# A change to a kernel

A Trainium2 kernel in Tile for eight cores. Each change is traced through the code before it is run; then its result is given, and at the end why.

## The inputs

From the reference program:

~~~python
D_MODEL = 1024
BATCH = 1
SEQ = 128
DEPTH = 1
DEC_BATCH = 1
DEC_SEQ = 2048
PAST_LEN = 128
GRID_W = 64
EPS = 1e-6
A_WIDTH = D_MODEL // 2
A_HEADS = 4
A_DV = A_WIDTH // A_HEADS
A_KWIDTH = A_WIDTH // 2
A_DK = A_KWIDTH // A_HEADS
A_RANK = 16
A_TAU = 16.0
A_CHUNK = 64
B_WIDTH = D_MODEL // 4
B_KSIZE = 31
C_WIDTH = D_MODEL // 4
C_HEADS = 4
C_HEAD_DIM = C_WIDTH // C_HEADS
C_CHUNK = 128
MIX_WIDTH = A_WIDTH + B_WIDTH + C_WIDTH
D_FF = 4 * D_MODEL
N_MOD = 6
IN_SPLITS = (
    A_KWIDTH,
    2 * A_KWIDTH,
    2 * A_KWIDTH + A_WIDTH,
    2 * A_KWIDTH + 2 * A_WIDTH,
    2 * A_KWIDTH + 2 * A_WIDTH + 2 * A_RANK,
    2 * A_KWIDTH + 2 * A_WIDTH + 2 * A_RANK + 2 * B_WIDTH,
)
IN_WIDTH = 2 * A_KWIDTH + 2 * A_WIDTH + 2 * A_RANK + 2 * B_WIDTH + 2 * C_WIDTH
kernel_name = "hybrid_gla_conformer_gmlp_diffusion_step"
_drawn_inputs = setup_float32
def setup_float32(seed: int = 0) -> dict:
    key = jax.random.key(0)
    ks = jax.random.split(key, 32)
    f32 = jnp.float32
    L = DEPTH
    def nrm(k, shape, scale):
        return jax.random.normal(k, shape, f32) * scale
    return {
        "x_prompt": nrm(ks[0], (BATCH, SEQ, D_MODEL), 1.0),
        "x_sample": nrm(ks[1], (DEC_BATCH, DEC_SEQ, D_MODEL), 1.0),
        "c": nrm(ks[2], (DEC_BATCH, D_MODEL), 1.0),
        "state_gla": nrm(ks[3], (DEC_BATCH, DEPTH, 2, A_HEADS, A_DK, A_DV), 1.0),
        "c_ctx": nrm(ks[4], (D_MODEL,), 1.0),
        "w_mod": nrm(ks[5], (L, D_MODEL, N_MOD * D_MODEL), 0.5 * D_MODEL ** -0.5),
        "b_mod": nrm(ks[6], (L, N_MOD * D_MODEL), 0.05),
        "norm1_g": 1.0 + nrm(ks[7], (L, D_MODEL), 0.05),
        "w_in": nrm(ks[8], (L, D_MODEL, IN_WIDTH), D_MODEL ** -0.5),
        "w_a_gate": nrm(ks[9], (L, 2, A_RANK, A_KWIDTH), A_RANK ** -0.5),
        "b_a_gate": nrm(ks[10], (L, 2, A_KWIDTH), 0.5),
        "a_norm_g": 1.0 + nrm(ks[11], (L, A_DV), 0.05),
        "w_dw": nrm(ks[12], (L, B_KSIZE, 1, B_WIDTH), B_KSIZE ** -0.5),
        "b_ln_g": 1.0 + nrm(ks[13], (L, B_WIDTH), 0.05),
        "b_ln_b": nrm(ks[14], (L, B_WIDTH), 0.05),
        "c_ln_g": 1.0 + nrm(ks[15], (L, C_WIDTH), 0.05),
        "c_ln_b": nrm(ks[16], (L, C_WIDTH), 0.05),
        "w_s": nrm(ks[17], (L, C_HEADS, C_CHUNK, C_CHUNK), C_CHUNK ** -0.5),
        "b_s": 1.0 + nrm(ks[18], (L, C_HEADS, C_CHUNK), 0.1),
        "w_out": nrm(ks[19], (L, MIX_WIDTH, D_MODEL), MIX_WIDTH ** -0.5),
        "norm2_g": 1.0 + nrm(ks[20], (L, D_MODEL), 0.05),
        "w_ff1": nrm(ks[21], (L, D_MODEL, D_FF), D_MODEL ** -0.5),
        "w_ff2": nrm(ks[22], (L, D_FF, D_MODEL), D_FF ** -0.5),
        "final_g": 1.0 + nrm(ks[23], (D_MODEL,), 0.05),
    }
def setup_float32(seed=0):
    import zlib
    import numpy as np
    out = dict(_drawn_inputs(seed))
    spreads = {}
    factors = {'state_gla': 8.0,
     'a_norm_g': 6.779,
     'b_ln_g': 8.0,
     'b_ln_b': 8.0,
     'c_ln_g': 8.0,
     'c_ln_b': 8.0,
     'b_s': 5.139,
     'norm2_g': 4.658}
    for name, (base, spread) in spreads.items():
        noise = np.random.default_rng([zlib.crc32(name.encode()), seed]).standard_normal(out[name].shape)
        drawn = base * np.exp(spread * noise) if base else spread * noise
        out[name] = __import__('jax').numpy.asarray(drawn.astype(out[name].dtype))
    for name, factor in factors.items():
        out[name] = (out[name] * factor).astype(out[name].dtype)
    return out
def setup_inputs():
    return {k: jnp.asarray(v).astype(jnp.bfloat16) for k, v in setup_float32(0).items()}
~~~

## The kernel

This version passes the check below. Parts that the changes do not touch are left out, as marked.

~~~python
import concourse.bass as bass
from concourse import mybir
BF = mybir.dt.bfloat16
F32 = mybir.dt.float32
AF = mybir.ActivationFunctionType
ALU = mybir.AluOpType
EPS = 1e-6
ALL = [list(range(8))]
def input_shard_spec():
    return {"x_sample": (None, ("core_a", "core_b", "hbm"), None)}
def kernel(tc, ins, outs):
    nc = tc.nc
    PE, ACT, DVE, POOL, SP = nc.tensor, nc.scalar, nc.vector, nc.gpsimd, nc.sync
    pid = nc.partition_id()
    y_prompt, y_sample, new_state = outs
    W_IN, W_OUT, W_F1 = 0, 41984, 41984 + 16384
    SYNC = mybir.DependencyInfo(mybir.DependencyClass.Sync, mybir.DependencyReason.DATA)
    def after(later, earlier, why):
        tc.add_manual_dep(later.ins, earlier.ins.name, SYNC, reason=why)
    with (
        tc.tile_pool(name="wp", bufs=1) as wp,
        tc.tile_pool(name="keep", bufs=1) as kp,
        tc.psum_pool(name="ps", bufs=8) as pp,
    ):
        def ps(shape, dtype=F32, name="ps"):
            return pp.tile(shape, dtype, name=name, tag="ps")
        def kt(shape, dtype, name):
            return kp.tile(shape, dtype, name=name, tag=name)
        mixer = tc.tile_pool(name="mixer", bufs=1)
        mp = mixer.__enter__()
        def mt(shape, dtype, name, bufs=None, tag=None):
            tag = tag or name
            return mp.tile(shape, dtype, name=name, tag=tag) if bufs is None else mp.tile(
                shape, dtype, name=name, tag=tag, bufs=bufs)
        def rstd(out, in_):
            ACT.activation(out=out, in_=in_, func=AF.Ln, bias=epsc[0:out.shape[0], :])
            ACT.activation(out=out, in_=out, func=AF.Exp, scale=-0.5)
# ... lines 38 to 42 left out
        DEPTH = 2
        gate = []
        def load(out, in_):
            d = SP.dma_start(out=out, in_=in_)
            if len(stream) >= DEPTH:
                after(d, stream[-DEPTH], "at most two weight loads in flight")
            elif gate:
                after(d, gate[0], "weights behind the first exchange")
            stream.append(d)
        xs = [mt([128, 1024], BF, f"x{i}") for i in range(3)]
        xo = mt([16, 1024], BF, "xo")
        vst = mt([96, 128], BF, "vst")
        wm1 = mt([128, 8, 256], BF, "wm1")
        wm2 = wp.tile([128, 8, 512], BF, name="wm2", offset=W_F1 + 16384)
        wmod = ins["w_mod"][0].rearrange("(k p) n -> p k n", p=128)
# ... lines 58 to 66 left out
        assert off == 93
        def vload(eng, key):
            src = ins[key]
            full = src[:] if len(src.shape) == 1 else src[:].flatten()
            n = 1
            for s in src.shape:
                n *= s
            eng.dma_start(out=vst[voff[key]:voff[key] + n // 128, :], in_=full.rearrange("(r p) -> r p", p=128))
# ... lines 75 to 79 left out
        SP.dma_start(out=wm1[:], in_=wmod[:, :, bass.ds(pid * 256, 256)])
        SP.dma_start(out=xs[0][:], in_=xsrc[0, 0:128, :])
        SP.dma_start(out=xs[1][:], in_=xsrc[0, 128:256, :])
        SP.dma_start(out=xs[2][:], in_=ins["x_prompt"][0])
        SP.dma_start(out=xo[:], in_=ins["x_prompt"][0, bass.ds(pid * 16, 16), :])
        for key in vkeys[2:]:
            vload(SP, key)
        ident = kt([128, 128], BF, "ident")
        POOL.memset(ident[:], 1.0)
        POOL.affine_select(out=ident[:], in_=ident[:], compare_op=ALU.is_equal, fill=0.0, base=0,
                           pattern=[[-1, 128]], channel_multiplier=1)
        def vec(key, i=0, n=1):
            return vT[:, voff[key] + i:voff[key] + i + n]
        vT = kt([128, 96], F32, "vT")
        warm = ps([128, 128])
        def keep_warm(n):
            for _ in range(n):
                PE.matmul(warm[:], ident[:], ident[:], start=True, stop=True)
# ... lines 98 to 104 left out
        DVE.tensor_single_scalar(out=chalf[:], in_=cps[:], scalar=0.5, op=ALU.mult)
        scT = mt([128, 2, 8], BF, "scT")
        DVE.scalar_tensor_tensor(out=scT[:].rearrange("p a b -> p (a b)"), in0=cth[:], scalar=1.0, in1=chalf[:],
                                 op0=ALU.add, op1=ALU.mult)
        def modpart(wm, n, name):
            mps = ps([2, n])
            for k in range(8):
                PE.matmul(mps[:], scT[:, :, k], wm[:, k, :], start=(k == 0), stop=(k == 7))
            mine = mt([2, n], BF, "mine" + name)
            gate.append(DVE.tensor_copy(out=mine[:], in_=mps[:]))
            every = mt([2, 8, n], BF, "every1", tag="evs") if name == "1" else wp.tile(
                [2, 8, n], BF, name="every2", offset=W_F1 + 16384 + 8192)
            with tc.collective(replica_groups=ALL, shared_outs=[every[:]], sems=1) as cc:
                (recv,) = cc.sems
                inc = cc.remote_dma_broadcast_einops(every[:], mine[:], remote_sem=recv, repeat="R p f -> S p R f")
                cc.wait_inc(recv, inc, acquire=[every[:]])
            return every
        def modT(every, n, base, name):
            nch = 8 * n // 128
            tps = ps([128, nch, 2])
            ev = every[:].rearrange("p r (h c) -> p (r h) c", c=128)
            for i in range(nch):
                PE.matmul(tps[:, i, :], ev[:, i, :], ident[0:2, 0:2], start=True, stop=True)
            t = kt([128, 2, nch], F32, "mod" + name)
            for w in range(2):
                DVE.tensor_tensor(out=t[:, w, :], in0=tps[:, :, w], in1=vec("b_mod", base, nch), op=ALU.add)
            return t
        ev1 = modpart(wm1, 256, "1")
        win = ins["w_in"][0].rearrange("(k p) n -> p k n", p=128)
        groups = {"lrglu": (1536, 2080), "k": (256, 512), "v": (512, 1024), "q": (0, 256),
                  "g": (1024, 1536), "uv": (2080, 2592)}
        wi = {}
        o = W_IN
        for g, (a, b) in groups.items():
            kk = 8 if b - a == 256 else 4
            wi[g] = []
            for h in range(8 // kk):
                t = wp.tile([128, kk, b - a], BF, name=f"wi_{g}{h}", offset=o)
                o += kk * (b - a) * 2
                wi[g].append(t)
        def load_win(g):
            a, b = groups[g]
            for h, t in enumerate(wi[g]):
                kk = t.shape[1]
                load(t[:], win[:, h * kk:(h + 1) * kk, a:b])
        def W(g, k, a, b):
            kk = wi[g][0].shape[1]
            return wi[g][k // kk][:, k % kk, a:b]
        load_win("lrglu")
        load_win("k")
        wg = mt([33, 512], BF, "wg")
        POOL.memset(wg[:], 0.0)
        SP.dma_start(out=wg[0:16, 0:256], in_=ins["w_a_gate"][0, 0])
        SP.dma_start(out=wg[16:32, 256:512], in_=ins["w_a_gate"][0, 1])
        SP.dma_start(out=wg[32:33, :], in_=ins["b_a_gate"][:].flatten().rearrange("(o n) -> o n", o=1))
        wdr = mt([8, 8, 4, 32], BF, "wdr")
        POOL.memset(wdr[:], 0.0)
        wds = ins["w_dw"][0].rearrange("t o (g c) -> t (o g) c", c=32)
        for t in range(4):
            n = 8 if t < 3 else 7
            SP.dma_start(out=wdr[0:n, :, t, :], in_=wds[t::4])
        load_win("v")
        for h in range(2):
            load(wm2[:, 4 * h:4 * h + 4, :], wmod[:, 4 * h:4 * h + 4, bass.ds(2048 + pid * 512, 512)])
        load_win("q")
        wsr = mt([128, 4, 128], BF, "wsr")
        SP.dma_start(out=wsr[:], in_=ins["w_s"][0].rearrange("h p q -> p h q"))
        bsb = mt([128, 2, 128], BF, "bsb")
        for g in range(2):
            SP.dma_start(out=bsb[g * 64:(g + 1) * 64], in_=ins["b_s"][0].rearrange("(ct g) p -> g ct p", g=2)[g]
                         .partition_broadcast(64))
        load_win("g")
        lng = mt([128, 256], BF, "lng")
        lnb = mt([128, 256], BF, "lnb")
        SP.dma_start(out=lng[:], in_=ins["c_ln_g"][0].partition_broadcast(128))
        SP.dma_start(out=lnb[:], in_=ins["c_ln_b"][0].partition_broadcast(128))
        s0 = mt([128, 4, 128], BF, "s0")
        sg = ins["state_gla"][0, 0].rearrange("z (hp g) d v -> z hp g d v", g=2)
        for z in range(2):
            for hp in range(2):
                SP.dma_start(out=s0[:, z * 2 + hp, :], in_=sg[z, hp].rearrange("g d v -> (g d) v"))
        load_win("uv")
        wo = []
        for q in range(4):
            t = wp.tile([128, 2, 1024], BF, name=f"wo{q}", offset=W_OUT + q * 4096)
            load(t[:], ins["w_out"][0].rearrange("(k p) n -> p k n", p=128)[:, 2 * q:2 * q + 2, :])
            wo.append(t)
        f1 = []
        f1s = ins["w_ff1"][0].rearrange("(k p) n -> p k n", p=128)
        def load_f1(j):
            base = W_F1 + j * 16384 if j < 3 else W_IN
            for q in range(4):
                t = wp.tile([128, 8, 256], BF, name=f"f1_{j}{q}", offset=base + q * 4096)
                c0 = j * 1024 + q * 256
                load(t[:], f1s[:, :, c0:c0 + 256])
                f1.append(t)
# ... lines 201 to 203 left out
        POOL.affine_select(out=msk[:, 0, :], in_=msk[:, 0, :], compare_op=ALU.is_ge, fill=0.0, base=0,
                           pattern=[[1, 128]], channel_multiplier=-1)
        POOL.affine_select(out=msk[:, 1, :], in_=msk[:, 1, :], compare_op=ALU.is_ge, fill=0.0, base=0,
                           pattern=[[-1, 128]], channel_multiplier=1)
        half = mt([128, 2], BF, "half")
        POOL.memset(half[:], 1.0 / 16)
        POOL.affine_select(out=half[:, 0:1], in_=half[:, 0:1], compare_op=ALU.is_ge, fill=0.0, base=63,
                           pattern=[[0, 1]], channel_multiplier=-1)
        POOL.affine_select(out=half[:, 1:2], in_=half[:, 1:2], compare_op=ALU.is_ge, fill=0.0, base=-64,
                           pattern=[[0, 1]], channel_multiplier=1)
        half32 = mt([128, 2], F32, "half32")
        DVE.tensor_copy(out=half32[:], in_=half[:])
# ... lines 216 to 226 left out
        DVE.tensor_tensor(out=cen_d[:], in0=ident[:], in1=cen_o[:], op=ALU.add)
        ones_d = kt([128, 128], BF, "ones_d")
# ... lines 229 to 234 left out
        DVE.tensor_copy(out=mcore[:], in_=cmpt[:, :, bass.ds(7 - pid, 8)])
        msko = mt([128, 2, 16], BF, "msko")
        DVE.tensor_copy(out=msko[:], in_=msk[:, :, bass.ds(pid * 16, 16)])
        vps = ps([128, 96], BF)
        PE.transpose(vps[:, 0:93], vst[0:93, :], ident[0:93, 0:93])
        DVE.tensor_copy(out=vT[:, 0:93], in_=vps[:, 0:93])
# ... lines 241 to 251 left out
        xh = mt([128, 8, 384], BF, "xh")
# ... lines 253 to 264 left out
        for k in range(8):
# ... lines 266 to 270 left out
            else:
                ACT.activation(out=hT[:, k, 272:400], in_=xh[:, k, 256:384], func=AF.Identity,
                               scale=A1[:, 1, k:k + 1], bias=m1[:, 1, k:k + 1])
        DVE.tensor_copy(out=hT[:, :, 0:16], in_=hT[:, :, bass.ds(272 + pid * 16, 16)])
        def zT(grp, c0, n=128, a=16, b=400):
            p = ps([n, b - a])
            for k in range(8):
                PE.matmul(p[:], W(grp, k, c0, c0 + n), hT[:, k, a:b], start=(k == 0), stop=(k == 7))
            return p
        mod32 = mt([128, 32], BF, "mod32")
        DVE.tensor_tensor(out=mod32[:], in0=ident[:, 0:32], in1=ident[:, 32:64], op=ALU.add)
        for g in range(2, 4):
            DVE.tensor_tensor(out=mod32[:], in0=mod32[:], in1=ident[:, 32 * g:32 * g + 32], op=ALU.add)
        cwp = ps([128, 8, 8])
        for g in range(8):
            PE.matmul(cwp[:, g, :], wdr[:, g].rearrange("q t c -> q (t c)"), ident[0:8, 0:8], start=True, stop=True)
        cw = mt([128, 8, 8], BF, "cw")
        DVE.tensor_single_scalar(out=cw[:], in_=cwp[:], scalar=0.5, op=ALU.mult)
        dgw = wp.tile([128, 8, 8, 32], BF, name="dgw", offset=W_F1 + 2 * 16384)
        for g in range(8):
            POOL.tensor_tensor(out=dgw[:, g], in0=mod32[:].unsqueeze(1).to_broadcast([128, 8, 32]),
                               in1=cw[:, g].unsqueeze(2).to_broadcast([128, 8, 32]), op=ALU.mult)
        xcpad = mt([128, 2, 476], BF, "xcpad")
        POOL.memset(xcpad[:], 0.0)
        xcp = mt([128, 2, 158], BF, "xcp")
        POOL.memset(xcp[:], 0.0)
        ths = []
        for ct in range(2):
            pb = zT("lrglu", 32 + 256 + ct * 128)
            th = mt([128, 384], BF, "th", bufs=2)
            ACT.activation(out=th[:], in_=pb[:], func=AF.Tanh, scale=0.5)
            ths.append(th)
        lrT = mt([33, 384], BF, "lrT")
        POOL.memset(lrT[32:33, :], 1.0)
        p = zT("lrglu", 0, 32)
        ACT.copy(out=lrT[0:32, :], in_=p[:])
        for ct in range(2):
            th = ths[ct]
            pa = zT("lrglu", 32 + ct * 128)
            rowsv = xcpad[:, ct, 0:470].rearrange("p (r s) -> p r s", s=94)[:, 0:4, 15:79]
            DVE.scalar_tensor_tensor(out=rowsv, in0=th[:, 0:256].rearrange("p (r s) -> p r s", s=64), scalar=1.0,
                                     in1=pa[:, 0:256].rearrange("p (r s) -> p r s", s=64), op0=ALU.add, op1=ALU.mult)
            DVE.scalar_tensor_tensor(out=xcp[:, ct, 15:143], in0=th[:, 256:384], scalar=1.0, in1=pa[:, 256:384],
                                     op0=ALU.add, op1=ALU.mult)
            DVE.tensor_copy(out=xcpad[:, ct, 376:422], in_=xcp[:, ct, bass.ds(pid * 16, 46)])
        xim = wp.tile([128, 8, 472], BF, name="xim", offset=W_F1 + 2 * 16384 + 4096)
        xcd = nc.dram_tensor("xcd", (8, 32, 476), BF)
        SP.dma_start(out=xcd[:].rearrange("(a g) c l -> (g c) a l", a=2), in_=xcpad[:])
        for t in range(4):
            SP.dma_start(out=xim[t * 32:(t + 1) * 32], in_=xcd[:, :, t:t + 472].rearrange("g c l -> c g l"))
        nc.scalar.preload_act_table_set("natural_log_exp_and_others")
        la = []
        for c in range(3):
            lp = ps([128, 512])
            PE.matmul(lp[:], lrT[:, c * 128:(c + 1) * 128], wg[:], start=True, stop=True)
            lx = mt([128, 512], F32, "lx", bufs=2)
            ACT.activation(out=lx[:], in_=lp[:], func=AF.Abs)
            ACT.activation(out=lx[:], in_=lx[:], func=AF.Exp, scale=-1.0)
            ACT.activation(out=lx[:], in_=lx[:], func=AF.Ln, bias=1.0)
# ... lines 330 to 337 left out
        for c in range(3):
# ... lines 339 to 342 left out
            t = mt([128, 512], BF, f"vN{c}")
            DVE.tensor_copy(out=t[:], in_=p[:])
            vN.append(t)
        xT = kt([128, 8, 272], BF, "xT")
        for k in range(8):
            tp = ps([128, 272], BF)
            PE.transpose(tp[:, 0:16], xo[:, k * 128:(k + 1) * 128], ident[0:16, 0:16])
            for i in range(2):
                PE.transpose(tp[:, 16 + i * 128:16 + (i + 1) * 128], xs[i][:, k * 128:(k + 1) * 128], ident[:])
            DVE.tensor_copy(out=xT[:, k, :], in_=tp[:])
        et = mt([128, 3, 4, 2], F32, "et")
        tot = ps([128, 3, 4, 2])
        bps = []
        for c in range(3):
            bp = ps([128, 4, 128])
            for zh in range(4):
                PE.matmul(bp[:, zh, :], la[c][:, zh * 128:(zh + 1) * 128], tri[:, zh // 2, :], start=True, stop=True)
            for zh in range(4):
                PE.matmul(tot[:, c, zh, :], la[c][:, zh * 128:(zh + 1) * 128], half[:], start=True, stop=True)
# ... lines 362 to 380 left out
        D = mt([128, 2, 4], F32, "D")
# ... lines 382 to 384 left out
        for hp in range(2):
            p = zT("q", hp * 128, 128, 0, 272)
            ACT.mul(out=qT[:, hp, :], in_=p[:], mul=0.125)
        def sums(c):
            ke = mt([128, 4, 128], BF, "ke", bufs=2)
            for zh in range(4):
                DVE.tensor_scalar(out=ke[:, zh, :], in0=kd[c][:, zh, :], scalar1=es[:, c, zh:zh + 1], scalar2=None,
                                  op0=ALU.mult)
            kp_ = ps([128, 4, 128], BF)
            for zh in range(4):
                PE.transpose(kp_[:, zh, :], ke[:, zh, :], ident[:])
            kn = mt([128, 4, 128], BF, "kn", bufs=2)
            (DVE.tensor_copy if c % 2 else ACT.copy)(out=kn[:], in_=kp_[:])
            kv = ps([128, 4, 128])
            for zh in range(4):
                for g in range(2):
                    h = 2 * (zh % 2) + g
                    PE.matmul(kv[g * 64:g * 64 + 64, zh, :], kn[:, zh, g * 64:g * 64 + 64],
                              vN[c][:, h * 128:(h + 1) * 128], start=True, stop=True)
            return kv
        msg = mt([128, 4, 129], BF, "msg")
        A0s = mt([128, 4, 128], F32, "A0s", tag="x0")
        kv0, kv1 = sums(0), sums(1)
        kvs = (kv0, kv1)
        for z in range(2):
            near, far = z, 1 - z
            ACT.copy(out=A0s[:, 2 * z:2 * z + 2, :], in_=kvs[near][:, 2 * z:2 * z + 2, :])
            for zh in range(2 * z, 2 * z + 2):
                DVE.scalar_tensor_tensor(out=msg[:, zh, 0:128], in0=A0s[:, zh, :], scalar=et[:, far, zh, 1 - z:2 - z],
                                         in1=kvs[far][:, zh, :], op0=ALU.mult, op1=ALU.add)
        DVE.tensor_tensor(out=msg[:, :, 128], in0=D[:, 0, :], in1=D[:, 1, :], op=ALU.mult)
# ... lines 416 to 418 left out
            inc = cc.remote_dma_broadcast_einops(evs[:], msg[:].rearrange("p a b -> p (a b)"), remote_sem=recv,
                                                 repeat="R p f -> S p R f")
            cc.wait_inc(recv, inc, acquire=[evs[:]])
        ev2 = modpart(wm2, 512, "2")
        kv2 = sums(2)
        Ap = mt([128, 4, 128], BF, "Ap", tag="x1")
        ACT.copy(out=Ap[:], in_=kv2[:])
        ns = new_state[0, 0].rearrange("z (hp g) d v -> z hp g d v", g=2)
        qd = []
        for c in range(3):
            ep = mt([128, 4, 128], BF, "ep", bufs=2)
            ACT.activation(out=ep[:], in_=bps[c][:], func=AF.Exp)
            n = 16 if c == 2 else 128
            q0 = 0 if c == 2 else 16 + c * 128
            tq = mt([128, 4, n], BF, f"qd{c}")
            for z in range(2):
                e = ep[:, 2 * z:2 * z + 2, bass.ds(pid * 16, 16)] if c == 2 else ep[:, 2 * z:2 * z + 2, :]
                DVE.tensor_tensor(out=tq[:, 2 * z:2 * z + 2, :], in0=e, in1=qT[:, :, q0:q0 + n], op=ALU.mult)
            qd.append(tq)
        for z in range(2):
            for hp in range(2):
                SP.dma_start(out=ns[z, hp].rearrange("g d v -> (g d) v"), in_=Ap[:, z * 2 + hp, :])
        nc.scalar.preload_act_table_set("gelu_apprx_tanh_and_others")
        mixT = kt([128, 8, 272], BF, "mixT")
        ybf = mt([128, 2, 272], BF, "ybf")
        def conv(ct):
            yp = ps([128, 5, 64])
            for q in range(8):
                for g in range(4):
                    xr = xim[:, 4 * ct + g, 0:470].rearrange("p (r s) -> p r s", s=94)[:, :, 4 * q:4 * q + 64]
                    PE.matmul(yp[32 * g:32 * g + 32], dgw[:, 4 * ct + g, q, :], xr, start=(q == 0), stop=(q == 7))
            ypf = yp[:].rearrange("p a b -> p (a b)")
            ACT.copy(out=ybf[:, ct, 16:272], in_=ypf[:, 0:256])
            ACT.copy(out=ybf[:, ct, 0:16], in_=ypf[:, 256:272])
        han = mt([128, 1], F32, "han")
        DVE.tensor_single_scalar(out=han[:], in_=vec("a_norm_g"), scalar=0.5, op=ALU.mult)
        G = mt([128, 4, 272], BF, "G")
        for h in range(4):
            p = zT("g", h * 128, 128, 0, 272)
            th = mt([128, 272], BF, "th", bufs=2)
            ACT.activation(out=th[:], in_=p[:], func=AF.Tanh, scale=0.5)
            gt = mt([128, 272], BF, "gt", bufs=2)
            DVE.scalar_tensor_tensor(out=gt[:], in0=th[:], scalar=1.0, in1=p[:], op0=ALU.add, op1=ALU.mult)
            DVE.tensor_scalar(out=G[:, h, :], in0=gt[:], scalar1=han[:], scalar2=None, op0=ALU.mult)
        am = [[None, None] for _ in range(3)]
        for c in range(3):
            n = 16 if c == 2 else 128
            m = msko if c == 2 else msk
            for g in range(2):
                sl = slice(g * 64, g * 64 + 64)
# ... lines 469 to 477 left out
        tp = ps([128, 4, 128], BF)
        for h in range(4):
            PE.transpose(tp[:, h, :], wsr[:, h, :], ident[:])
        DVE.tensor_copy(out=wsT[:], in_=tp[:])
        wso = mt([128, 4, 16], BF, "wso")
        DVE.tensor_copy(out=wso[:], in_=wsT[:, :, bass.ds(pid * 16, 16)])
        bso = mt([128, 2, 16], BF, "bso")
        DVE.tensor_copy(out=bso[:], in_=bsb[:, :, bass.ds(pid * 16, 16)])
        uT = mt([128, 2, 272], BF, "uT")
        vga = mt([128, 3, 256], F32, "vga", tag="xh")
        vgs = [vga[:, c, :] for c in range(3)]
        mv = mt([128, 3, 2], F32, "mv")
        for c in range(3):
            p = ps([128, 256])
            for k in range(8):
                PE.matmul(p[:], hT[:, k, 16 + c * 128:16 + (c + 1) * 128], W("uv", k, 256, 512), start=(k == 0),
                          stop=(k == 7))
            vg = vgs[c]
# ... lines 496 to 499 left out
        rv = mt([128, 3], F32, "rv")
        DVE.tensor_single_scalar(out=rv[:], in_=mv[:, :, 1], scalar=EPS, op=ALU.add)
        POOL.tensor_tensor(out=rv[:], in0=rv[:], in1=mhalf[:].to_broadcast([128, 3]), op=ALU.pow)
        for ct in range(2):
            p = zT("uv", ct * 128, 128, 0, 272)
            ACT.activation(out=uT[:, ct, :], in_=p[:], func=AF.Gelu_apprx_tanh)
        conv(0)
        conv(1)
        nc.scalar.preload_act_table_set("natural_log_exp_and_others")
        for c in range(3):
            vn = mt([128, 256], BF, "vn", bufs=2)
            DVE.tensor_scalar(out=vn[:], in0=vgs[c], scalar1=mv[:, c, 0:1], scalar2=rv[:, c:c + 1],
                              op0=ALU.subtract, op1=ALU.mult)
            DVE.tensor_tensor(out=vn[:], in0=vn[:], in1=lng[:], op=ALU.mult)
            DVE.tensor_tensor(out=vn[:], in0=vn[:], in1=lnb[:], op=ALU.add)
# ... lines 515 to 525 left out
        Wt = mt([128, 9, 4], F32, "Wt")
# ... lines 527 to 531 left out
        with tc.high_priority():
# ... lines 533 to 543 left out
            DVE.tensor_tensor(out=Wt[:, 8, 0:2], in0=sfx[:, 0, 0:2], in1=Dm[:, 0, 0:2], op=ALU.mult)
            DVE.tensor_tensor(out=Wt[:, 8, 2:4], in0=sfx[:, 7, 2:4], in1=Dm[:, 7, 2:4], op=ALU.mult)
            for z in range(2):
                zz = slice(2 * z, 2 * z + 2)
                DVE.tensor_tensor(out=Wt[:, 0:8, zz], in0=sfx[:, 0:8, zz],
                                  in1=mcore[:, z, :].unsqueeze(2).to_broadcast([128, 8, 2]), op=ALU.mult)
        Sp = ps([128, 4, 128])
        nd = 0
        for zh in range(4):
            for j in range(9):
                dj = mt([128, 128], BF, "dj", bufs=8)
                if nd % 3 == 2:
                    POOL.tensor_scalar(out=dj[:], in0=ident[:], scalar1=Wt[:, j, zh:zh + 1], scalar2=None, op0=ALU.mult)
                else:
                    DVE.tensor_scalar(out=dj[:], in0=ident[:], scalar1=Wt[:, j, zh:zh + 1], scalar2=None, op0=ALU.mult)
                nd += 1
                src = ed[:, j, zh, 0:128] if j < 8 else s0[:, zh, :]
                PE.matmul(Sp[:, zh, :], dj[:], src, start=(j == 0), stop=(j == 8))
        sqc = mt([128, 2, 272], BF, "sqc")
        ycs = mt([128, 2, 272], BF, "ycs")
        for ct in range(2):
            yc = ps([128, 272])
            PE.matmul(yc[:], cen_d[:], ybf[:, ct, :], start=True, stop=False)
            PE.matmul(yc[:], cen_o[:], ybf[:, 1 - ct, :], start=False, stop=True)
            ACT.activation(out=sqc[:, ct, :], in_=yc[:], func=AF.Square)
            DVE.tensor_copy(out=ycs[:, ct, :], in_=yc[:])
        var = ps([128, 272])
        for ct in range(2):
# ... lines 572 to 574 left out
        for ct in range(2):
            yn = mt([128, 272], BF, "yn", bufs=2)
            DVE.tensor_tensor(out=yn[:], in0=ycs[:, ct, :], in1=rsc[:], op=ALU.mult)
            zc = mt([128, 272], BF, "zc", bufs=2)
            DVE.tensor_scalar(out=zc[:], in0=yn[:], scalar1=vec("b_ln_g", ct), scalar2=vec("b_ln_b", ct),
                              op0=ALU.mult, op1=ALU.add)
            ez = mt([128, 272], F32, "ez", bufs=2, tag="lx")
            DVE.tensor_single_scalar(out=ez[:], in_=zc[:], scalar=-80.0, op=ALU.max)
            ACT.activation(out=ez[:], in_=ez[:], func=AF.Exp, scale=-1.0)
            DVE.tensor_single_scalar(out=ez[:], in_=ez[:], scalar=1.0, op=ALU.add)
            DVE.reciprocal(out=ez[:], in_=ez[:])
            DVE.tensor_tensor(out=mixT[:, 4 + ct, :], in0=ez[:], in1=zc[:], op=ALU.mult)
        eD = mt([128, 4], F32, "eD")
        for z in range(2):
            zz = slice(2 * z, 2 * z + 2)
            far, near = (1, 0) if z == 0 else (0, 1)
            DVE.tensor_tensor(out=eD[:, zz], in0=D[:, near, zz], in1=et[:, far, zz, z], op=ALU.mult)
            for hp in range(2):
# ... lines 593 to 637 left out
        with tc.tile_pool(name="late", bufs=1, reuse_waits="tile") as lp_:
            def lt(shape, dtype, name, bufs=None, tag=None):
                tag = tag or name
                return lp_.tile(shape, dtype, name=name, tag=tag) if bufs is None else lp_.tile(
                    shape, dtype, name=name, tag=tag, bufs=bufs)
            f2 = []
            f2s = ins["w_ff2"][0].rearrange("(k p) n -> p k n", p=128)
            for j in range(16):
                if j < 4:
                    t = wp.tile([128, 2, 1024], BF, name=f"f2_{j}", offset=W_IN + 16384 + j * 4096)
# ... lines 648 to 651 left out
            GRP = ((0, 144), (144, 272))
            SEG = (((1, 0, 16), (0, 16, 144)), ((0, 144, 272),))
            x1T = lt([128, 8, 272], F32, "x1T")
            h2T = [lt([128, 8, b - a], BF, f"h2T{n}") for n, (a, b) in enumerate(GRP)]
            def w_out(n):
                a0, b0 = GRP[n]
                ms2 = ps([128, b0 - a0])
# ... lines 659 to 669 left out
                return ms2
            def norm2(n, ms2):
                a0, b0 = GRP[n]
                rs2 = lt([128, b0 - a0], F32, f"rs2{n}")
                rstd(rs2[:], ms2[:])
                for k in range(8):
                    xn = lt([128, b0 - a0], F32, "xn", bufs=2)
                    DVE.tensor_tensor(out=xn[:], in0=x1T[:, k, a0:b0], in1=rs2[:], op=ALU.mult)
                    for w, a, b in SEG[n]:
                        ACT.activation(out=h2T[n][:, k, a - a0:b - a0], in_=xn[:, a - a0:b - a0], func=AF.Identity,
                                       scale=A2[:, w, k:k + 1], bias=m2[:, w, 8 + k:9 + k])
            aT = [lt([128, 32, b - a], BF, f"aT{n}") for n, (a, b) in enumerate(GRP)]
            def ff1(n, j):
                a0, b0 = GRP[n]
                p = ps([128, b0 - a0])
                w1 = f1[j // 2]
                c0 = (j % 2) * 128
                for k in range(8):
                    PE.matmul(p[:], w1[:, k, c0:c0 + 128], h2T[n][:, k, :], start=(k == 0), stop=(k == 7))
                r = lt([128, b0 - a0], BF, f"r{n}", bufs=3)
                ACT.activation(out=r[:], in_=p[:], func=AF.Relu)
                DVE.tensor_tensor(out=aT[n][:, j, :], in0=r[:], in1=r[:], op=ALU.mult)
# ... lines 692 to 702 left out
            OUT = (((16, 144), (0, 16)), ((144, 272),))
            evn = 0
            for n, (a0, b0) in enumerate(GRP):
                ssq = ps([128, 2])
                yps = [ps([b - a, 1024], BF) for a, b in OUT[n]]
                for i in range(8):
                    p = ps([128, b0 - a0])
                    for j in range(32):
                        PE.matmul(p[:], f2[j // 2][:, j % 2, i * 128:(i + 1) * 128], aT[n][:, j, :], start=(j == 0),
                                  stop=(j == 31))
                    x2 = lt([128, b0 - a0], F32, f"x2{n}", bufs=2)
                    for w, a, b in SEG[n]:
                        DVE.scalar_tensor_tensor(out=x2[:, a - a0:b - a0], in0=p[:, a - a0:b - a0],
                                                 scalar=m2[:, w, 24 + i:25 + i], in1=x1T[:, i, a:b], op0=ALU.mult,
                                                 op1=ALU.add)
                    sq = lt([128, b0 - a0], BF, f"sq{n}", bufs=2)
                    ACT.activation(out=sq[:], in_=x2[:], func=AF.Square)
                    xg = lt([128, b0 - a0], BF, f"xg{n}", bufs=2)
                    DVE.tensor_scalar(out=xg[:], in0=x2[:], scalar1=vec("final_g", i), scalar2=None, op0=ALU.mult)
                    for o, (a, b) in enumerate(OUT[n]):
                        PE.matmul(ssq[0:b - a, o:o + 1], sq[:, a - a0:b - a0], ones_d[:, 0:1],
                                  start=(i == 0 and o == 0), stop=(i == 7), skip_group_check=True)
                        PE.transpose(yps[o][:, i * 128:(i + 1) * 128], xg[:, a - a0:b - a0], ident[:])
                for o, (a, b) in enumerate(OUT[n]):
                    q = b - a
                    rs3 = lt([128, 1], F32, f"rs3{evn}")
                    rstd(rs3[0:q, :], ssq[0:q, o:o + 1])
                    y = lt([q, 1024], BF, f"y{evn}")
                    ACT.mul(out=y[:, 0:512], in_=yps[o][:, 0:512], mul=rs3[0:q, :])
                    DVE.tensor_scalar(out=y[:, 512:1024], in0=yps[o][:, 512:1024], scalar1=rs3[0:q, :], scalar2=None,
                                      op0=ALU.mult)
                    e = wp.tile([q, 8, 1024], BF, name=f"evY{evn}", offset=W_F1 + evn * 16384)
# ... lines 735 to 745 left out
~~~

## The check

Each version is built for the chip and then run in the instruction-level simulator with its race detector on. The run must end, and the outputs must be finite and agree with the reference within bounds. A version can fail by a data race, a semaphore race, a deadlock, NaN or inf, wrong values, a read of memory that it has not written, or a refusal by the build. The simulator fills memory that was never written with NaN and refuses most reads of bytes that still belong to an earlier tile. Tile gives a tile its slot at its first write; tiles of one tag take their slots in the order in which the code first writes them, while other ready work may be reordered; a deadlock over slots is found when the kernel is built.

## Change 1, to the kernel above

~~~diff
--- before.py
+++ after.py
@@ -131,12 +131,12 @@
             return t
         ev1 = modpart(wm1, 256, "1")
         win = ins["w_in"][0].rearrange("(k p) n -> p k n", p=128)
-        groups = {"lrglu": (1536, 2080), "k": (256, 512), "v": (512, 1024), "q": (0, 256),
-                  "g": (1024, 1536), "uv": (2080, 2592)}
+        groups = {"lr": (1536, 1568), "k": (256, 512), "v": (512, 1024), "q": (0, 256), "glu": (1568, 2080),
+                  "uv": (2080, 2592), "g": (1024, 1536)}
         wi = {}
         o = W_IN
         for g, (a, b) in groups.items():
-            kk = 8 if b - a == 256 else 4
+            kk = 8 if b - a <= 256 else 4
             wi[g] = []
             for h in range(8 // kk):
                 t = wp.tile([128, kk, b - a], BF, name=f"wi_{g}{h}", offset=o)
@@ -150,40 +150,41 @@
         def W(g, k, a, b):
             kk = wi[g][0].shape[1]
             return wi[g][k // kk][:, k % kk, a:b]
-        load_win("lrglu")
+        load_win("lr")
         load_win("k")
         wg = mt([33, 512], BF, "wg")
         POOL.memset(wg[:], 0.0)
         SP.dma_start(out=wg[0:16, 0:256], in_=ins["w_a_gate"][0, 0])
         SP.dma_start(out=wg[16:32, 256:512], in_=ins["w_a_gate"][0, 1])
         SP.dma_start(out=wg[32:33, :], in_=ins["b_a_gate"][:].flatten().rearrange("(o n) -> o n", o=1))
+        load_win("v")
+        load_win("q")
+        load_win("glu")
         wdr = mt([8, 8, 4, 32], BF, "wdr")
         POOL.memset(wdr[:], 0.0)
         wds = ins["w_dw"][0].rearrange("t o (g c) -> t (o g) c", c=32)
         for t in range(4):
             n = 8 if t < 3 else 7
             SP.dma_start(out=wdr[0:n, :, t, :], in_=wds[t::4])
-        load_win("v")
-        for h in range(2):
-            load(wm2[:, 4 * h:4 * h + 4, :], wmod[:, 4 * h:4 * h + 4, bass.ds(2048 + pid * 512, 512)])
-        load_win("q")
         wsr = mt([128, 4, 128], BF, "wsr")
         SP.dma_start(out=wsr[:], in_=ins["w_s"][0].rearrange("h p q -> p h q"))
         bsb = mt([128, 2, 128], BF, "bsb")
         for g in range(2):
             SP.dma_start(out=bsb[g * 64:(g + 1) * 64], in_=ins["b_s"][0].rearrange("(ct g) p -> g ct p", g=2)[g]
                          .partition_broadcast(64))
-        load_win("g")
+        load_win("uv")
         lng = mt([128, 256], BF, "lng")
         lnb = mt([128, 256], BF, "lnb")
         SP.dma_start(out=lng[:], in_=ins["c_ln_g"][0].partition_broadcast(128))
         SP.dma_start(out=lnb[:], in_=ins["c_ln_b"][0].partition_broadcast(128))
+        for h in range(2):
+            load(wm2[:, 4 * h:4 * h + 4, :], wmod[:, 4 * h:4 * h + 4, bass.ds(2048 + pid * 512, 512)])
+        load_win("g")
         s0 = mt([128, 4, 128], BF, "s0")
         sg = ins["state_gla"][0, 0].rearrange("z (hp g) d v -> z hp g d v", g=2)
         for z in range(2):
             for hp in range(2):
                 SP.dma_start(out=s0[:, z * 2 + hp, :], in_=sg[z, hp].rearrange("g d v -> (g d) v"))
-        load_win("uv")
         wo = []
         for q in range(4):
             t = wp.tile([128, 2, 1024], BF, name=f"wo{q}", offset=W_OUT + q * 4096)
@@ -277,47 +278,10 @@
             for k in range(8):
                 PE.matmul(p[:], W(grp, k, c0, c0 + n), hT[:, k, a:b], start=(k == 0), stop=(k == 7))
             return p
-        mod32 = mt([128, 32], BF, "mod32")
-        DVE.tensor_tensor(out=mod32[:], in0=ident[:, 0:32], in1=ident[:, 32:64], op=ALU.add)
-        for g in range(2, 4):
-            DVE.tensor_tensor(out=mod32[:], in0=mod32[:], in1=ident[:, 32 * g:32 * g + 32], op=ALU.add)
-        cwp = ps([128, 8, 8])
-        for g in range(8):
-            PE.matmul(cwp[:, g, :], wdr[:, g].rearrange("q t c -> q (t c)"), ident[0:8, 0:8], start=True, stop=True)
-        cw = mt([128, 8, 8], BF, "cw")
-        DVE.tensor_single_scalar(out=cw[:], in_=cwp[:], scalar=0.5, op=ALU.mult)
-        dgw = wp.tile([128, 8, 8, 32], BF, name="dgw", offset=W_F1 + 2 * 16384)
-        for g in range(8):
-            POOL.tensor_tensor(out=dgw[:, g], in0=mod32[:].unsqueeze(1).to_broadcast([128, 8, 32]),
-                               in1=cw[:, g].unsqueeze(2).to_broadcast([128, 8, 32]), op=ALU.mult)
-        xcpad = mt([128, 2, 476], BF, "xcpad")
-        POOL.memset(xcpad[:], 0.0)
-        xcp = mt([128, 2, 158], BF, "xcp")
-        POOL.memset(xcp[:], 0.0)
-        ths = []
-        for ct in range(2):
-            pb = zT("lrglu", 32 + 256 + ct * 128)
-            th = mt([128, 384], BF, "th", bufs=2)
-            ACT.activation(out=th[:], in_=pb[:], func=AF.Tanh, scale=0.5)
-            ths.append(th)
         lrT = mt([33, 384], BF, "lrT")
         POOL.memset(lrT[32:33, :], 1.0)
-        p = zT("lrglu", 0, 32)
+        p = zT("lr", 0, 32)
         ACT.copy(out=lrT[0:32, :], in_=p[:])
-        for ct in range(2):
-            th = ths[ct]
-            pa = zT("lrglu", 32 + ct * 128)
-            rowsv = xcpad[:, ct, 0:470].rearrange("p (r s) -> p r s", s=94)[:, 0:4, 15:79]
-            DVE.scalar_tensor_tensor(out=rowsv, in0=th[:, 0:256].rearrange("p (r s) -> p r s", s=64), scalar=1.0,
-                                     in1=pa[:, 0:256].rearrange("p (r s) -> p r s", s=64), op0=ALU.add, op1=ALU.mult)
-            DVE.scalar_tensor_tensor(out=xcp[:, ct, 15:143], in0=th[:, 256:384], scalar=1.0, in1=pa[:, 256:384],
-                                     op0=ALU.add, op1=ALU.mult)
-            DVE.tensor_copy(out=xcpad[:, ct, 376:422], in_=xcp[:, ct, bass.ds(pid * 16, 46)])
-        xim = wp.tile([128, 8, 472], BF, name="xim", offset=W_F1 + 2 * 16384 + 4096)
-        xcd = nc.dram_tensor("xcd", (8, 32, 476), BF)
-        SP.dma_start(out=xcd[:].rearrange("(a g) c l -> (g c) a l", a=2), in_=xcpad[:])
-        for t in range(4):
-            SP.dma_start(out=xim[t * 32:(t + 1) * 32], in_=xcd[:, :, t:t + 472].rearrange("g c l -> c g l"))
         nc.scalar.preload_act_table_set("natural_log_exp_and_others")
         la = []
         for c in range(3):
@@ -343,13 +307,6 @@
             t = mt([128, 512], BF, f"vN{c}")
             DVE.tensor_copy(out=t[:], in_=p[:])
             vN.append(t)
-        xT = kt([128, 8, 272], BF, "xT")
-        for k in range(8):
-            tp = ps([128, 272], BF)
-            PE.transpose(tp[:, 0:16], xo[:, k * 128:(k + 1) * 128], ident[0:16, 0:16])
-            for i in range(2):
-                PE.transpose(tp[:, 16 + i * 128:16 + (i + 1) * 128], xs[i][:, k * 128:(k + 1) * 128], ident[:])
-            DVE.tensor_copy(out=xT[:, k, :], in_=tp[:])
         et = mt([128, 3, 4, 2], F32, "et")
         tot = ps([128, 3, 4, 2])
         bps = []
@@ -419,7 +376,6 @@
             inc = cc.remote_dma_broadcast_einops(evs[:], msg[:].rearrange("p a b -> p (a b)"), remote_sem=recv,
                                                  repeat="R p f -> S p R f")
             cc.wait_inc(recv, inc, acquire=[evs[:]])
-        ev2 = modpart(wm2, 512, "2")
         kv2 = sums(2)
         Ap = mt([128, 4, 128], BF, "Ap", tag="x1")
         ACT.copy(out=Ap[:], in_=kv2[:])
@@ -439,6 +395,50 @@
             for hp in range(2):
                 SP.dma_start(out=ns[z, hp].rearrange("g d v -> (g d) v"), in_=Ap[:, z * 2 + hp, :])
         nc.scalar.preload_act_table_set("gelu_apprx_tanh_and_others")
+        xcpad = mt([128, 2, 476], BF, "xcpad")
+        POOL.memset(xcpad[:], 0.0)
+        xcp = mt([128, 2, 158], BF, "xcp")
+        POOL.memset(xcp[:], 0.0)
+        ths = []
+        for ct in range(2):
+            pb = zT("glu", 256 + ct * 128)
+            th = mt([128, 384], BF, "th", bufs=2)
+            ACT.activation(out=th[:], in_=pb[:], func=AF.Tanh, scale=0.5)
+            ths.append(th)
+        for ct in range(2):
+            th = ths[ct]
+            pa = zT("glu", ct * 128)
+            rowsv = xcpad[:, ct, 0:470].rearrange("p (r s) -> p r s", s=94)[:, 0:4, 15:79]
+            DVE.scalar_tensor_tensor(out=rowsv, in0=th[:, 0:256].rearrange("p (r s) -> p r s", s=64), scalar=1.0,
+                                     in1=pa[:, 0:256].rearrange("p (r s) -> p r s", s=64), op0=ALU.add, op1=ALU.mult)
+            DVE.scalar_tensor_tensor(out=xcp[:, ct, 15:143], in0=th[:, 256:384], scalar=1.0, in1=pa[:, 256:384],
+                                     op0=ALU.add, op1=ALU.mult)
+            DVE.tensor_copy(out=xcpad[:, ct, 376:422], in_=xcp[:, ct, bass.ds(pid * 16, 46)])
+        xim = wp.tile([128, 8, 472], BF, name="xim", offset=W_F1 + 2 * 16384 + 4096)
+        xcd = nc.dram_tensor("xcd", (8, 32, 476), BF)
+        SP.dma_start(out=xcd[:].rearrange("(a g) c l -> (g c) a l", a=2), in_=xcpad[:])
+        for t in range(4):
+            SP.dma_start(out=xim[t * 32:(t + 1) * 32], in_=xcd[:, :, t:t + 472].rearrange("g c l -> c g l"))
+        mod32 = mt([128, 32], BF, "mod32")
+        DVE.tensor_tensor(out=mod32[:], in0=ident[:, 0:32], in1=ident[:, 32:64], op=ALU.add)
+        for g in range(2, 4):
+            DVE.tensor_tensor(out=mod32[:], in0=mod32[:], in1=ident[:, 32 * g:32 * g + 32], op=ALU.add)
+        cwp = ps([128, 8, 8])
+        for g in range(8):
+            PE.matmul(cwp[:, g, :], wdr[:, g].rearrange("q t c -> q (t c)"), ident[0:8, 0:8], start=True, stop=True)
+        cw = mt([128, 8, 8], BF, "cw")
+        DVE.tensor_single_scalar(out=cw[:], in_=cwp[:], scalar=0.5, op=ALU.mult)
+        dgw = wp.tile([128, 8, 8, 32], BF, name="dgw", offset=W_F1 + 2 * 16384)
+        for g in range(8):
+            POOL.tensor_tensor(out=dgw[:, g], in0=mod32[:].unsqueeze(1).to_broadcast([128, 8, 32]),
+                               in1=cw[:, g].unsqueeze(2).to_broadcast([128, 8, 32]), op=ALU.mult)
+        xT = kt([128, 8, 272], BF, "xT")
+        for k in range(8):
+            tp = ps([128, 272], BF)
+            PE.transpose(tp[:, 0:16], xo[:, k * 128:(k + 1) * 128], ident[0:16, 0:16])
+            for i in range(2):
+                PE.transpose(tp[:, 16 + i * 128:16 + (i + 1) * 128], xs[i][:, k * 128:(k + 1) * 128], ident[:])
+            DVE.tensor_copy(out=xT[:, k, :], in_=tp[:])
         mixT = kt([128, 8, 272], BF, "mixT")
         ybf = mt([128, 2, 272], BF, "ybf")
         def conv(ct):
@@ -450,16 +450,6 @@
             ypf = yp[:].rearrange("p a b -> p (a b)")
             ACT.copy(out=ybf[:, ct, 16:272], in_=ypf[:, 0:256])
             ACT.copy(out=ybf[:, ct, 0:16], in_=ypf[:, 256:272])
-        han = mt([128, 1], F32, "han")
-        DVE.tensor_single_scalar(out=han[:], in_=vec("a_norm_g"), scalar=0.5, op=ALU.mult)
-        G = mt([128, 4, 272], BF, "G")
-        for h in range(4):
-            p = zT("g", h * 128, 128, 0, 272)
-            th = mt([128, 272], BF, "th", bufs=2)
-            ACT.activation(out=th[:], in_=p[:], func=AF.Tanh, scale=0.5)
-            gt = mt([128, 272], BF, "gt", bufs=2)
-            DVE.scalar_tensor_tensor(out=gt[:], in0=th[:], scalar=1.0, in1=p[:], op0=ALU.add, op1=ALU.mult)
-            DVE.tensor_scalar(out=G[:, h, :], in0=gt[:], scalar1=han[:], scalar2=None, op0=ALU.mult)
         am = [[None, None] for _ in range(3)]
         for c in range(3):
             n = 16 if c == 2 else 128
@@ -503,6 +493,17 @@
         for ct in range(2):
             p = zT("uv", ct * 128, 128, 0, 272)
             ACT.activation(out=uT[:, ct, :], in_=p[:], func=AF.Gelu_apprx_tanh)
+        ev2 = modpart(wm2, 512, "2")
+        han = mt([128, 1], F32, "han")
+        DVE.tensor_single_scalar(out=han[:], in_=vec("a_norm_g"), scalar=0.5, op=ALU.mult)
+        G = mt([128, 4, 272], BF, "G")
+        for h in range(4):
+            p = zT("g", h * 128, 128, 0, 272)
+            th = mt([128, 272], BF, "th", bufs=2)
+            ACT.activation(out=th[:], in_=p[:], func=AF.Tanh, scale=0.5)
+            gt = mt([128, 272], BF, "gt", bufs=2)
+            DVE.scalar_tensor_tensor(out=gt[:], in0=th[:], scalar=1.0, in1=p[:], op0=ALU.add, op1=ALU.mult)
+            DVE.tensor_scalar(out=G[:, h, :], in0=gt[:], scalar1=han[:], scalar2=None, op0=ALU.mult)
         conv(0)
         conv(1)
         nc.scalar.preload_act_table_set("natural_log_exp_and_others")
@@ -548,17 +549,21 @@
                 DVE.tensor_tensor(out=Wt[:, 0:8, zz], in0=sfx[:, 0:8, zz],
                                   in1=mcore[:, z, :].unsqueeze(2).to_broadcast([128, 8, 2]), op=ALU.mult)
         Sp = ps([128, 4, 128])
-        nd = 0
+        Wb = mt([128, 9, 4], BF, "Wb")
+        DVE.tensor_copy(out=Wb[:], in_=Wt[:])
+        djs = []
+        for j in range(9):
+            if j < 4:
+                dj = wp.tile([128, 4, 128], BF, name=f"dj{j}", offset=W_F1 + 2 * 16384 + 11648 + j * 1024)
+            else:
+                dj = mt([128, 4, 128], BF, f"dj{j}", bufs=2, tag=("ke", "ke", "kn", "kn", "ep")[j - 4])
+            DVE.tensor_tensor(out=dj[:], in0=ident[:].unsqueeze(1).to_broadcast([128, 4, 128]),
+                              in1=Wb[:, j, :].unsqueeze(2).to_broadcast([128, 4, 128]), op=ALU.mult)
+            djs.append(dj)
         for zh in range(4):
             for j in range(9):
-                dj = mt([128, 128], BF, "dj", bufs=8)
-                if nd % 3 == 2:
-                    POOL.tensor_scalar(out=dj[:], in0=ident[:], scalar1=Wt[:, j, zh:zh + 1], scalar2=None, op0=ALU.mult)
-                else:
-                    DVE.tensor_scalar(out=dj[:], in0=ident[:], scalar1=Wt[:, j, zh:zh + 1], scalar2=None, op0=ALU.mult)
-                nd += 1
                 src = ed[:, j, zh, 0:128] if j < 8 else s0[:, zh, :]
-                PE.matmul(Sp[:, zh, :], dj[:], src, start=(j == 0), stop=(j == 8))
+                PE.matmul(Sp[:, zh, :], djs[j][:, zh, :], src, start=(j == 0), stop=(j == 8))
         sqc = mt([128, 2, 272], BF, "sqc")
         ycs = mt([128, 2, 272], BF, "ycs")
         for ct in range(2):
@@ -581,8 +586,8 @@
             ez = mt([128, 272], F32, "ez", bufs=2, tag="lx")
             DVE.tensor_single_scalar(out=ez[:], in_=zc[:], scalar=-80.0, op=ALU.max)
             ACT.activation(out=ez[:], in_=ez[:], func=AF.Exp, scale=-1.0)
-            DVE.tensor_single_scalar(out=ez[:], in_=ez[:], scalar=1.0, op=ALU.add)
-            DVE.reciprocal(out=ez[:], in_=ez[:])
+            ACT.activation(out=ez[:], in_=ez[:], func=AF.Ln, bias=1.0)
+            ACT.activation(out=ez[:], in_=ez[:], func=AF.Exp, scale=-1.0)
             DVE.tensor_tensor(out=mixT[:, 4 + ct, :], in0=ez[:], in1=zc[:], op=ALU.mult)
         eD = mt([128, 4], F32, "eD")
         for z in range(2):
@@ -705,11 +710,19 @@
             for n, (a0, b0) in enumerate(GRP):
                 ssq = ps([128, 2])
                 yps = [ps([b - a, 1024], BF) for a, b in OUT[n]]
+                def tail(i, sq, xg):
+                    for o, (a, b) in enumerate(OUT[n]):
+                        PE.matmul(ssq[0:b - a, o:o + 1], sq[:, a - a0:b - a0], ones_d[:, 0:1],
+                                  start=(i == 0 and o == 0), stop=(i == 7), skip_group_check=True)
+                        PE.transpose(yps[o][:, i * 128:(i + 1) * 128], xg[:, a - a0:b - a0], ident[:])
+                done = None
                 for i in range(8):
                     p = ps([128, b0 - a0])
                     for j in range(32):
                         PE.matmul(p[:], f2[j // 2][:, j % 2, i * 128:(i + 1) * 128], aT[n][:, j, :], start=(j == 0),
                                   stop=(j == 31))
+                    if done:
+                        tail(*done)
                     x2 = lt([128, b0 - a0], F32, f"x2{n}", bufs=2)
                     for w, a, b in SEG[n]:
                         DVE.scalar_tensor_tensor(out=x2[:, a - a0:b - a0], in0=p[:, a - a0:b - a0],
@@ -719,10 +732,8 @@
                     ACT.activation(out=sq[:], in_=x2[:], func=AF.Square)
                     xg = lt([128, b0 - a0], BF, f"xg{n}", bufs=2)
                     DVE.tensor_scalar(out=xg[:], in0=x2[:], scalar1=vec("final_g", i), scalar2=None, op0=ALU.mult)
-                    for o, (a, b) in enumerate(OUT[n]):
-                        PE.matmul(ssq[0:b - a, o:o + 1], sq[:, a - a0:b - a0], ones_d[:, 0:1],
-                                  start=(i == 0 and o == 0), stop=(i == 7), skip_group_check=True)
-                        PE.transpose(yps[o][:, i * 128:(i + 1) * 128], xg[:, a - a0:b - a0], ident[:])
+                    done = (i, sq, xg)
+                tail(*done)
                 for o, (a, b) in enumerate(OUT[n]):
                     q = b - a
                     rs3 = lt([128, 1], F32, f"rs3{evn}")
~~~

### Trace

1. Hunks in order.
 - `groups`: "lrglu" splits into "lr" (1536, 1568) and "glu" (1568, 2080); "g" goes last; `kk = 8 if b - a <= 256`. Touches wp offsets from `W_IN`.
 - Load order: wg, v, q, glu, wdr, wsr, bsb, uv, lng/lnb, wm2, g, s0.
 - The conv preparation (mod32, cwp, cw, dgw, xcpad, xcp, xim, xcd) moves behind the table preload that follows the stores of `Ap`; `zT("lr", 0, 32)` stays.
 - The xT transposes move to the same later place; `ev2 = modpart(wm2, 512, "2")` moves behind uT.
 - G and han move behind ev2, before conv(0).
 - dj becomes nine [128,4,128] tiles: j<4 in wp, the rest on tags ke, ke, kn, kn, ep; new Wb in BF.
 - ez: Ln and Exp on ACT replace the add and reciprocal.
 - `tail` is delayed by one i.

2. Offsets in wp. lr: kk=8, 8*32*2 = 512 B. k: 4096. v: kk=4, two of 4096 = 8192. q: 4096. glu: 8192. uv: 8192. g: 8192. Sum 512+4096+8192+4096+24576 = 41472. Before: lrglu 2*4*544*2 = 8704, k 4096, v 8192, q 4096, g 8192, uv 8192 = 41472. `W_OUT` is 41984, so both end 512 B short of it. Disjoint.

3. Columns. glu spans 1568 to 2080, which is old lrglu+32. Old calls used 32+256+ct*128 and 32+ct*128; the new use 256+ct*128 and ct*128. Equal columns. `W` divides by `wi[g][0].shape[1]`: for lr kk=8, k//8=0. Correct.

4. Fixed-offset reuse of W_IN. f1 j=3 takes W_IN..W_IN+16384 and f2_0..3 take W_IN+16384..32768. Old bytes 0–16384 held lrglu, k and part of v; the new hold lr (0–512), k (–4608), v (–12800), q up to 16896. So f1_3 now also waits on q readers, and f2_0..3 overlap q's end, glu (16896–25088), uv (25088–33280). Does any load there stand before a reader in the code, making a cycle on SP? The `load_f1` call sites are left out, except that f1 j=3 cannot be written before its predecessors in these bytes are released. The weight loads are chained by `stream[-DEPTH]`, so a blocked load blocks later ones. wm2 at W_F1+16384 (8192 B) and every2 at W_F1+16384+8192 overlap f1 j=1 (W_F1+16384..32768); dgw, xim and dj overlap f1 j=2.

5. Does the chain make a cycle? wm2 and g are loaded through the chain ahead of wo and f1. wm2 is read by `modpart(wm2...)`, and f1_1 waits for ev2's readers. The readers of ev2 need scT, mine2 and vT, none of which depends on f1. G needs "g", loaded ahead of wo. dgw and xim depend on glu and wdr, both ahead of f1 in the load order; dj depends on Wt, which is computed. No loop is shown; the `load_f1` calls are unprinted, so their place is not guessed.

6. Bytes at W_F1+2*16384: dgw 8*8*32*2 = 4096; xim at +4096, 8*472*2 = 7552, ending at 11648. dj at 11648 + j*1024, each 4*128*2 = 1024, ending at 11648+4096 = 15744 < 16384. No overlap. All lie inside f1 j=2's range.

7. ev2 position. Is m2 or A2 or anything from `modT(ev2...)` read before the new place? Printed reads of m2/A2 are in norm2 and the final stage. modT for "2" is in left-out lines. Between the old and new place, the left-out lines 469–477 and 496–499 hold attention and LN code; whether one names ev2 is not printed, and the diff does not alter them. The old order put ev2 before Ap. `mine2` has its own tag.

8. The `every1` tag. `every = mt(..., tag="evs") if name == "1"`; evs, the GLA exchange, uses the same tag with bufs 1. Two collectives with sems=1 formerly ran as evs then ev2; still evs then ev2 in code order, on all cores alike. `gate.append` still adds entry 1, but only `gate[0]` is used. Is `gate[0]` set before the loads? `modpart(wm1,...)` precedes `load_win("lr")`. Yes.

9. Tags. th (bufs 2): before, order was two glu ths, then G's four; unchanged: ths 0, 1 then G's. ths[0] is read by DVE before G's first th is needed. `th` is [128,384] then [128,272], shared slot of maximum size. xT: `A0s` takes tag "x0" and `Ap` tag "x1". With bufs=1, A0s's first write needs xs[0] released. A release depends on all accessors of xs[0]. Formerly the last readers of xs[0] and xs[1] were the xT transposes, placed ahead of `A0s`. Now the transposes of `xs[i][:, ...]`, i in 0..1, come in the code after A0s and Ap are written.

10. Question: does that make a deadlock or a read of replaced bytes? `xs = [mt([128, 1024], BF, f"x{i}") ...]` has tags x0, x1, x2 with one slot each. A0s is `mt([128, 4, 128], F32, "A0s", tag="x0")`: 2048 B, the same slot as xs[0]. The slot is granted at A0s's first write, `ACT.copy(out=A0s[:, 2 * z:...])`, once xs[0]'s release has fired; the release depends on every accessor, including the moved `PE.transpose(tp[...], xs[0][...], ident[:])`. So A0s waits for the transposes that now stand later.

11. Can the transposes run first? They need xs, ident, xo and a "ps" slot for `tp`, and xT has its own kt tag. Tiles of tag "ps" are first written in code order, with eight slots. Each tp is a ps tile placed after everything ahead in the code: kv2 (`sums(2)`), and the glu pb, pa and cwp tiles. kv0 and kv1 are ps tiles ahead of A0s; they hold their slots until the msg reads, which need A0s. kp_ of `sums(2)` and kv2 must be first written before tp; kv2's reader is `ACT.copy(out=Ap[:], in_=kv2[:])`, and Ap itself has tag "x1", so it waits for xs[1]'s transposes.

12. Counting ps slots before the first tp. bps[0..2] are held until the `ep` activations, which come after A0s in code but need no A0s. kv0, kv1 are held by A0s: 2. kv2 is held by Ap: 3. Even so, five others could pass the kp_, pb, pa, cwp tiles, each freed by ACT or DVE work. Slots alone therefore do not settle it.

13. Do the predecessors of tp depend on A0s otherwise? pb is read by the Tanh into `th`, no A0s. pa, cwp need only glu and wdr. The rows of ke and kn in sums(2) reuse the ke and kn slots of sums(0), released by transposes and by the kv matmuls; no A0s. So with free reordering the tp's could run ahead of A0s on PE, ACT and DVE. But xT has eight tps, each freed by its DVE copy; fine on slots: bps can drain into `ep` with two bufs, whose readers are DVE multiplies with qT. ep c=2 needs the first ep freed by tq writes; no A0s.

14. This correction of step 11 leaves the ps order satisfiable only if the scheduler may pull later work past a blocked A0s write; step 13 assumed that ready work may be reordered, which is stated for Tile. The remaining blocker would be a tile between A0s and the transposes, of ordered tag, that depends on msg. evs has tag "evs"; its predecessor every1 is read by modT, no loop. x0 and x1 order: A0s and Ap each follow xs. dma of Ap to ns on SP needs Ap; the `xcd` stores on SP follow and do not gate the transposes.

15. Is there one more link? Load chain: glu and wdr are loaded independently of msg. pb needs glu, ahead of wm2 on the chain; its predecessors wait only on earlier DMAs and `gate[0]`. Nothing there needs A0s. The preload of the table set is ordered with ACT activations: `preload_act_table_set("gelu_apprx_tanh_and_others")` stands after the ep activations and before the Tanh. If Tanh must follow the preload, and the preload must follow earlier ACT work, including `ACT.copy(out=A0s...)` and `ACT.copy(out=Ap...)`, the loop closes: A0s waits xs[0] transposes, tp waits on pb/pa by ps order, pb's slot needs Tanh. But eight slots: held kv0, kv1, kv2, pb0, pb1, pa0, pa1, cwp is eight (bps drained by ep), so the first tp has no slot until one frees; pb frees by Tanh, pa by th, and cwp frees through cw on DVE, which needs no Tanh. Then the eight tps would cycle through that one slot. Whether the ep activations also drain past A0s depends on that same order: otherwise bps adds three and kv2 cannot even be reached with room.

16. ACT order in the code: A0s is an ACT write ahead of ep, Tanh. If the scheduler keeps ACT reorderable, bps drains; if a table preload pins the order, only ep, ahead of the preload, may pass A0s. The preload's pinning is a builder matter not printed.

17. The rest. Wb: Wt to BF, operands of `DVE.tensor_tensor` in SBUF, legal; bf16 weights give rounding of order 2^-9, as dj was bf16 already. dj tags ke/kn bufs=2: two new tiles each, predecessors in sums done; ep one new tile, earlier readers done. All djs are live with slots enough (4 wp, 2, 2, 1). ez: in exact arithmetic exp(-ln(1+e^80)) is finite, since x was clamped at -80. ACT sets have both. In `tail`, sq and xg have bufs 2 and tail(i-1) runs before sq of i+1 is needed; the `ssq` flags start at i=0, o=0 only, so no order changes. For n=0, o=1 in quadrant 0 shares a cleared bank and overwrites. Closed.

18. Weighing. The riskiest change is the xT block falling behind A0s and Ap, which share the tags of xs[0] and xs[1]: on the printed lines the tile is replaced in the code before its last reads. A slot reuse that must wait for readers placed later, behind ps tiles of ordered tag and ACT work that depends on the waiting copies, is the likely cycle at build. The other places close. The forecast is a deadlock found when the kernel is built.

Verdict before the run: it deadlocks (chance of passing: 10 in 100).

### Result

The version deadlocked.

~~~text
concourse.bass_interp.DeadlockException: Deadlock detected!
Tile A0s_580 (needed by I-623, InstTensorCopy from kernel.py::368) is waiting for a slot of tag 'x0' of pool 'mixer' (bufs=1); all of that tag's slots are held by x0_117.
Tile f1_10_1362 (needed by I-1363, InstDMACopy from kernel.py::46) is waiting for a slot of tag 'offset=74752 bytes=4096 bufs=1 align_bytes=32' of pool 'wp' (bufs=1); live tiles on the bytes of that tag's free slots: wm2_123.
Tile f1_11_1364 (needed by I-1365, InstDMACopy from kernel.py::46) is waiting for a slot of tag 'offset=78848 bytes=4096 bufs=1 align_bytes=32' of pool 'wp' (bufs=1); live tiles on the bytes of that tag's free slots: wm2_123.
If the tiles on a line above must be live at the same time, raise bufs= for their tag or give some of them another tag.
If tiles on the same bytes must be live at the same time, give one of them other bytes, for example with offset= or a larger ring window.
Core 0, ins I-624, InstTensorScalarPtr from kernel.py::370 deadlocked waiting for instruction I-623, InstTensorCopy from kernel.py::368 to complete in instruction I-624
Core 0, ins I-625, InstTensorScalarPtr from kernel.py::370 deadlocked waiting for instruction I-623, InstTensorCopy from kernel.py::368 to complete in instruction I-625
Core 0, ins I-625, InstTensorScalarPtr from kernel.py::370 deadlocked waiting for instruction I-624, InstTensorScalarPtr from kernel.py::370 to start in instruction I-625
Core 0, ins I-626, InstTensorCopy from kernel.py::368 deadlocked waiting for instruction I-624, InstTensorScalarPtr from kernel.py::370 to complete in instruction I-626
Core 0, ins I-626, InstTensorCopy from kernel.py::368 deadlocked waiting for instruction I-625, InstTensorScalarPtr from kernel.py::370 to complete in instruction I-626
Core 0, ins I-626, InstTensorCopy from kernel.py::368 deadlocked waiting for instruction I-623, InstTensorCopy from kernel.py::368 to start in instruction I-626
[cut]
~~~

## Why change 1 failed

Another version passed the same check. Against the failing version:

~~~diff
--- before.py
+++ after.py
@@ -360,7 +360,8 @@
                               vN[c][:, h * 128:(h + 1) * 128], start=True, stop=True)
             return kv
         msg = mt([128, 4, 129], BF, "msg")
-        A0s = mt([128, 4, 128], F32, "A0s", tag="x0")
+        buf = mt([128, 1536], F32, "buf", tag="xh")
+        A0s = buf[:, 0:512].rearrange("p (z v) -> p z v", z=4)
         kv0, kv1 = sums(0), sums(1)
         kvs = (kv0, kv1)
         for z in range(2):
@@ -377,7 +378,7 @@
                                                  repeat="R p f -> S p R f")
             cc.wait_inc(recv, inc, acquire=[evs[:]])
         kv2 = sums(2)
-        Ap = mt([128, 4, 128], BF, "Ap", tag="x1")
+        Ap = mt([128, 4, 128], BF, "Ap", tag="en1")
         ACT.copy(out=Ap[:], in_=kv2[:])
         ns = new_state[0, 0].rearrange("z (hp g) d v -> z hp g d v", g=2)
         qd = []
@@ -474,7 +475,7 @@
         bso = mt([128, 2, 16], BF, "bso")
         DVE.tensor_copy(out=bso[:], in_=bsb[:, :, bass.ds(pid * 16, 16)])
         uT = mt([128, 2, 272], BF, "uT")
-        vga = mt([128, 3, 256], F32, "vga", tag="xh")
+        vga = buf[:, 512:1280].rearrange("p (c w) -> p c w", c=3)
         vgs = [vga[:, c, :] for c in range(3)]
         mv = mt([128, 3, 2], F32, "mv")
         for c in range(3):
@@ -584,10 +585,11 @@
             DVE.tensor_scalar(out=zc[:], in0=yn[:], scalar1=vec("b_ln_g", ct), scalar2=vec("b_ln_b", ct),
                               op0=ALU.mult, op1=ALU.add)
             ez = mt([128, 272], F32, "ez", bufs=2, tag="lx")
-            DVE.tensor_single_scalar(out=ez[:], in_=zc[:], scalar=-80.0, op=ALU.max)
+            DVE.scalar_tensor_tensor(out=ez[:], in0=zc[:], scalar=-1.0, in1=zc[:], op0=ALU.mult, op1=ALU.max)
             ACT.activation(out=ez[:], in_=ez[:], func=AF.Exp, scale=-1.0)
             ACT.activation(out=ez[:], in_=ez[:], func=AF.Ln, bias=1.0)
-            ACT.activation(out=ez[:], in_=ez[:], func=AF.Exp, scale=-1.0)
+            DVE.scalar_tensor_tensor(out=ez[:], in0=zc[:], scalar=0.0, in1=ez[:], op0=ALU.min, op1=ALU.subtract)
+            ACT.activation(out=ez[:], in_=ez[:], func=AF.Exp)
             DVE.tensor_tensor(out=mixT[:, 4 + ct, :], in0=ez[:], in1=zc[:], op=ALU.mult)
         eD = mt([128, 4], F32, "eD")
         for z in range(2):
~~~

The message names `A0s` waiting for tag 'x0' (bufs=1), "all of that tag's slots are held by x0_117". `x0_117` is `xs[0]`. Pool "mixer" has `bufs=1` and the tags "x0" and "x1" ask for no more, so each has one slot, and a slot is released only after every reader of its tile. The change moved the last reader, `PE.transpose(tp[...], xs[i][:, ...], ident[:])`, behind `A0s`, tag "x0", and `Ap`, tag "x1". In the passing kernel the xT block stood before `et`, so both tiles had been read by then.

The transposes were not reached first. Their `tp` tiles stand in the ordered tag "ps" behind `kv0`, `kv1` and `kv2`. `kv0` and `kv1` are held until the `A0s` copies and msg reads run. `Ap`, the reader of `kv2`, would wait on `xs[1]` in the same way, but the message lists neither `Ap` nor any tile of tag "ps" as waiting for a slot. The link that shuts the loop is not in the printed lines. Likely it is ACT order: `kn` for c=2 is an `ACT.copy` that stands behind the blocked `A0s` copy, so `kv2` is not written. The f1_10 and f1_11 lines are downstream: `wm2_123` waits for the later `modpart(wm2, 512, "2")`.

The repair cures it. `A0s` becomes part of `buf` on tag "xh" (1536 fp32 = 6144 B, as 8*384 bf16), `Ap` takes "en1", and `vga` takes `buf[:, 512:1280]`, so nothing waits on x0 or x1.

On a chip. The build stops while the instructions are being ordered, so no program exists and nothing reaches a chip.

The trace in hindsight. Forecast right. Steps 9 and 10 decided it: the transposes now follow `A0s` and `Ap` on tags "x0" and "x1", and the message names x0. Two steps are false. Step 15 says "bps adds three and kv2 cannot even be reached with room". Held are three bps, kv0 and kv1, which is 5; kp_ makes 6, and the `kn` copy has read it before kv2 is first written, so kv2 finds one of the 8 slots even if `tot` and `warm` are still held. Step 16 says that "only ep, ahead of the preload, may pass A0s"; the `kn` copy of `sums(2)` is also ACT work ahead of the preload that needs no `A0s`. The closing of the loop in steps 15, 16 and 18 rested on a guess about ACT and preload order; the message is cut and does not settle it. The f1 doubt of step 5 is settled as a consequence: f1_10 and f1_11 wait on `wm2_123`.

To carry over. When a block of reads is moved later in a Tile kernel, list each tile it reads and check whether another tile of the same one-slot tag is now first written before the moved reads. If so, trace whether those reads can run ahead, through the ordered tags they need.
